# A change to a kernel

A Trainium2 kernel in raw Bass for eight cores. Each change is traced through the code before it is run; then its result is given, and at the end why.

## The inputs

From the reference program:

~~~python
D_MODEL = 1024
BATCH = 4
SEQ = 4096
DEPTH = 1
N_Q_HEADS = 16
N_KV_HEADS = 4
HEAD_DIM = 64
Q_WIDTH = N_Q_HEADS * HEAD_DIM
KV_WIDTH = N_KV_HEADS * HEAD_DIM
WINDOW = 128
BLOCK = 128
GMLP_WIDTH = 1024
GMLP_GROUPS = 8
GMLP_GROUP_DIM = GMLP_WIDTH // GMLP_GROUPS
CHUNK = 128
D_FF = 4 * D_MODEL
LN_EPS = 1e-5
DEEPNORM_ALPHA = (2 * DEPTH) ** 0.25
DEEPNORM_BETA = (8 * DEPTH) ** -0.25
IN_SPLITS = (Q_WIDTH, KV_WIDTH, KV_WIDTH, 2 * GMLP_WIDTH, D_MODEL, D_MODEL)
IN_WIDTH = sum(IN_SPLITS)
kernel_name = "hybrid_swa_gmlp_gated_deepnorm"
def setup_inputs(seed: int = 0) -> dict:
    key = jax.random.key(seed)
    ks = jax.random.split(key, 18)
    f32 = jnp.float32
    L = DEPTH
    def nrm(k, shape, s):
        return jax.random.normal(k, shape, f32) * s
    return {
        "x": jax.random.normal(ks[0], (BATCH, SEQ, D_MODEL), f32),
        "w_in": nrm(ks[1], (L, D_MODEL, IN_WIDTH), D_MODEL ** -0.5),
        "b_in": nrm(ks[2], (L, IN_WIDTH), 0.02),
        "attn_sinks": nrm(ks[3], (L, N_Q_HEADS), 0.5),
        "gmlp_ln_g": 1.0 + nrm(ks[4], (L, GMLP_WIDTH), 0.05),
        "gmlp_ln_b": nrm(ks[5], (L, GMLP_WIDTH), 0.02),
        "gmlp_w_s": nrm(ks[6], (L, GMLP_GROUPS, CHUNK, CHUNK), CHUNK ** -0.5),
        "gmlp_b_s": 1.0 + nrm(ks[7], (L, GMLP_GROUPS, CHUNK), 0.1),
        "w_branch_attn": nrm(ks[8], (L, Q_WIDTH, D_MODEL), Q_WIDTH ** -0.5),
        "w_branch_gmlp": nrm(ks[9], (L, GMLP_WIDTH, D_MODEL), GMLP_WIDTH ** -0.5),
        "w_out": nrm(ks[10], (L, D_MODEL, D_MODEL), DEEPNORM_BETA * D_MODEL ** -0.5),
        "ln1_g": 1.0 + nrm(ks[11], (L, D_MODEL), 0.05),
        "ln1_b": nrm(ks[12], (L, D_MODEL), 0.02),
        "w_up": nrm(ks[13], (L, D_MODEL, D_FF), D_MODEL ** -0.5),
        "w_down": nrm(ks[14], (L, D_FF, D_MODEL), DEEPNORM_BETA * D_FF ** -0.5),
        "ln2_g": 1.0 + nrm(ks[15], (L, D_MODEL), 0.05),
        "ln2_b": nrm(ks[16], (L, D_MODEL), 0.02),
    }
~~~

## The kernel

This version passes the check below. Parts that the changes do not touch are left out, as marked.

~~~python
import contextlib
import numpy as np
import concourse.bass as bass
import concourse.mybir as mybir
from concourse.bass_utils import run_bass_kernel_spmd
F32 = mybir.dt.float32
BF16 = mybir.dt.bfloat16
AF = mybir.ActivationFunctionType
ALU = mybir.AluOpType
AX = mybir.AxisListType
D = 1024
SEQ = 4096
BATCH = 4
NCORES = 8
TOK = 2048
NB = 8
G = NB * 128
NG = TOK // G
NSLOT = 6
ALPHA = 2.0 ** 0.25
EPS = 1e-5
IN_W = 5632
DFF = 4096
NEG = -1.0e30
class Buf:
    __slots__ = ("name", "last_w", "readers")
    def __init__(self, name):
        self.name = name
        self.last_w = None
        self.readers = []
class Op:
    __slots__ = ("eng", "fn", "deps", "dma", "chan", "ndma", "signal", "ev_sem", "ev_val", "cost", "table", "alt")
    def __init__(self, eng, fn, dma, chan, ndma):
        self.eng = eng
        self.fn = fn
        self.deps = set()
        self.dma = dma
        self.chan = chan
# ... lines 39 to 45 left out
ENGS = ("pe", "act", "dve", "pool", "sp")
class Prog:
    def __init__(self, nc, same_engine_sync=True):
        self.nc = nc
        self.ops = {e: [] for e in ENGS}
        self.same_engine_sync = same_engine_sync
    def op(self, eng, fn, reads=(), writes=(), dma=False, chan=None, ndma=1):
        o = Op(eng, fn, dma, chan, ndma)
        for b in reads:
            if b.last_w is not None:
                o.deps.add(b.last_w)
        for b in writes:
            if b.last_w is not None:
                o.deps.add(b.last_w)
            for r in b.readers:
                o.deps.add(r)
        for b in reads:
            b.readers.append(o)
        for b in writes:
            b.last_w = o
            b.readers = []
        o.deps.discard(o)
        if dma:
            if chan is None:
                chan = (list(writes) + list(reads))[0]
            o.chan = chan
        self.ops[eng].append(o)
        return o
    @staticmethod
    def alias_after(new_bufs, old_bufs):
        acc = []
        for b in old_bufs:
            if b.last_w is not None:
                acc.append(b.last_w)
            acc += b.readers
        for nb in new_bufs:
            nb.readers = nb.readers + acc
# ... lines 83 to 137 left out
    def build(self, final_waits=()):
# ... lines 139 to 165 left out
        with contextlib.ExitStack() as st:
            esem = {e: st.enter_context(nc.semaphore("s_" + e)) for e in ENGS if e != "sp"}
            csem = {id(c): st.enter_context(nc.semaphore("c_%d" % i)) for i, c in enumerate(chans)}
# ... lines 169 to 206 left out
            def _(eng):
                run("pe", eng)
            @block.scalar
            def _(eng):
                run("act", eng)
            @block.vector
            def _(eng):
                run("dve", eng)
            @block.gpsimd
            def _(eng):
                run("pool", eng)
            @block.sync
            def _(eng):
                run("sp", eng, tail=final_waits)
def build_program():
    nc = bass.Bass("TRN2", target_bir_lowering=False)
    def din(name, shape):
        return nc.dram_tensor(name, list(shape), F32, kind="ExternalInput").ap()
    NW = 33
# ... lines 226 to 238 left out
    amask0_d = din("amask0", [128, 256])
    ident_d = din("ident", [128, 128])
    y_d = nc.dram_tensor("y", [TOK, D], F32, kind="ExternalOutput").ap()
    with contextlib.ExitStack() as st:
        def sb(name, shape, dt=F32):
            return st.enter_context(nc.sbuf_tensor(name, list(shape), dt))
        P = Prog(nc)
        xT = sb("xT_s", [128, 8 * (G + 128)], BF16)
        xp = {"h": xT[:, 0:1024].rearrange("p (k t) -> p k t", k=8),
              0: xT[:, 1024:5120].rearrange("p (k t) -> p k t", k=8), 1: xT[:, 5120:9216].rearrange("p (k t) -> p k t", k=8)}
        reg1 = sb("reg1", [128, 8192], F32)
        reg2 = sb("reg2", [128, 2, 8, 512], BF16)
        reg3 = sb("reg3", [128, 2, 8, 512], BF16)
        reg4 = sb("reg4", [128, 2, 8, 512], BF16)
        VW = 66
        KD = 4 * (G + 128)
        regK = sb("regK", [128, KD + (NB + 1) * 4 * VW], BF16)
        ring = [sb("ring%d" % i, [128, 4096], BF16) for i in range(NSLOT)]
        scr = sb("scr", [128, 12, 512], F32)
        lnbuf = sb("lnbuf", [128, 2, 1024], F32)
        Cg = sb("Cg", [128, 8, 128], F32)
        wsTb = sb("wsTb", [128, 8, 128], BF16)
        masks = sb("masks", [128, 2, 256], F32)
        ablk = sb("ablk", [128, 2, 4, 256], BF16)
        bcol = sb("bcol_s", [128, 52])
        hgate = sb("hgate", [128, 16])
        brow = sb("brow_s", [128, 256])
        identb = sb("identb", [128, 128], BF16)
        sinks = sb("sinks_s", [128, 16])
        negsink = sb("negsink", [128, 16])
        negsk4 = sb("negsk4", [128, 4])
        mhalf = sb("mhalf", [128, 1])
        NST = 4
        lst = sb("lst", [128, NST, 16])
        fin = sb("fin", [128, 24])
        B_fin = Buf("fin")
        amx = sb("amx", [128, 3, 8])
        bes = sb("bes", [128, 3, 32])
        den = sb("den", [128, 2, 8])
        ps = st.enter_context(nc.psum_tensor("ps", [128, 8, 512], F32))
        r1b = reg1[:].bitcast(BF16)
        uT = r1b[:, 8192:16384].rearrange("p (e t) -> p e t", e=8)
        vln = r1b[:, 0:8192].rearrange("p (b f) -> p b f", b=NB)
        mixb = reg1[:].rearrange("p (h e t) -> p h e t", h=2, e=8)
        x1 = reg1[:].rearrange("p (b f) -> p b f", b=NB)
        sgT = reg2
        x1T = reg2
        attnT = reg3
        qT = reg4
        mixT = reg4
        hreg = [reg3, reg4]
        kdT = regK[:, 0:KD].rearrange("p (h t) -> p h t", h=4)
        Vaug = regK[:, KD:].rearrange("p (b h w) -> p b h w", b=NB + 1, h=4)
        rK32 = regK[:, 0:6144].bitcast(F32)
        xres = [rK32[:, i * 1024:(i + 1) * 1024] for i in range(3)]
        bzv = rK32[:, 0:1024]
        B_ps = [Buf("ps%d" % i) for i in range(8)]
        B_h = [Buf("h%d" % i) for i in range(12)]
        B_ring = [[Buf("ring%d" % i)] for i in range(NSLOT)]
        B_st = [Buf("st%d" % i) for i in range(NST)]
        B_amx = [Buf("amx%d" % i) for i in range(3)]
        B_bes = [Buf("bes%d" % i) for i in range(3)]
        B_den = [Buf("den%d" % i) for i in range(2)]
        B_ablk = [Buf("ablk%d" % i) for i in range(2)]
        B_ln = Buf("ln")
        C = {n: Buf(n) for n in ("bcol", "hgate", "brow", "ident", "sinks", "wsT", "tril", "Cg", "wsTb", "masks", "mhalf", "ones", "warm")}
        def h2(i):
            return scr[:, i:i + 2, :].rearrange("p a n -> p (a n)"), [B_h[i], B_h[i + 1]]
        def h1(i):
            return scr[:, i, :], [B_h[i]]
        cyc = {}
        def rot(name, n):
            v = cyc.get(name, 0)
            cyc[name] = (v + 1) % n
            return v
        pool = {"banks": list(range(8)), "i": 0}
        def set_banks(banks):
            pool["banks"] = banks
            pool["i"] = 0
        spb = {"i": 0}
        def sbank():
            spb["i"] ^= 1
            return 6 + spb["i"]
        def bank():
            b = pool["banks"][pool["i"] % len(pool["banks"])]
            pool["i"] += 1
            return b
        def bank2():
            while pool["banks"][pool["i"] % len(pool["banks"])] % 2:
                pool["i"] += 1
            b = bank()
            bank()
            return b
        def flat2(b):
            return ps[:, b:b + 2, :].rearrange("p b n -> p (b n)")
        def timed(o, cost, table=None):
            o.cost = cost
            o.table = table
            return o
        def width(ap):
            n = 1
            for d_ in ap.shape[1:]:
                n *= d_
            return n
        def dve_cost(ap):
            return 0.17 + width(ap) / 940.0
        def tt(out, in0, in1, op, R, W, eng="dve"):
            return timed(P.op(eng, lambda e: e.tensor_tensor(out=out, in0=in0, in1=in1, op=op), reads=R, writes=W), dve_cost(out))
        def stt(out, in0, scalar, in1, op0, op1, R, W):
            return timed(P.op("dve", lambda e: e.scalar_tensor_tensor(out=out, in0=in0, scalar=scalar, in1=in1, op0=op0, op1=op1),
                              reads=R, writes=W), dve_cost(out))
        def ts(out, in0, s1, op0, R, W, s2=None, op1=None):
            if op1 is None:
                return timed(P.op("dve", lambda e: e.tensor_scalar(out=out, in0=in0, scalar1=s1, scalar2=None, op0=op0), reads=R, writes=W), dve_cost(out))
            return timed(P.op("dve", lambda e: e.tensor_scalar(out=out, in0=in0, scalar1=s1, scalar2=s2, op0=op0, op1=op1), reads=R, writes=W),
                         0.17 + width(out) / 1500.0)
        def act(out, in_, func, R, W, bias=0.0, scale=1.0):
            tab = "gelu" if func == AF.Gelu_apprx_tanh else "exp" if func == AF.Exp else None
            return timed(P.op("act", lambda e: e.activation(out=out, in_=in_, func=func, bias=bias, scale=scale), reads=R, writes=W),
                         0.28 + width(out) / 1120.0, tab)
        def either(out, in_, R, W, bias=None):
            func, b_ = (AF.Copy, 0.0) if bias is None else (AF.Identity, bias)
            o = timed(P.op("act", lambda e: e.activation(out=out, in_=in_, func=func, bias=b_, scale=1.0), reads=R, writes=W),
                      0.28 + width(out) / 1120.0)
            if bias is None:
                o.alt = (lambda e: e.tensor_copy(out=out, in_=in_), 0.17 + width(out) / 1500.0)
            else:
                o.alt = (lambda e: e.tensor_scalar(out=out, in0=in_, scalar1=bias, scalar2=None, op0=ALU.add), dve_cost(out))
            return o
        def cp(out, in_, R, W):
            return timed(P.op("dve", lambda e: e.tensor_copy(out=out, in_=in_), reads=R, writes=W), 0.17 + width(out) / 1500.0)
        def ld(dst, src, W, after=()):
            o = timed(P.op("sp", lambda e: e.dma_start(out=dst, in_=src), writes=W, dma=True), width(dst) / 600.0)
            o.deps.update(after)
            return o
        def mm8(out, lhs, rhs, R, W):
            pairs = [(lhs(k), rhs(k)) for k in range(8)]
            def f(e):
                r = None
                for k, (a, b) in enumerate(pairs):
                    r = e.matmul(out, lhsT=a, rhs=b, start=(k == 0), stop=(k == 7))
                return r
            return timed(P.op("pe", f, reads=R, writes=W), 8 * 0.216 * width(out) / 512)
        stream = []
        for g in range(NG):
            stream += [(g, "zv", 0), (g, "zv", 1), (g, "zu", 0), (g, "zu", 1), (g, "kv", 0), (g, "q", 0), (g, "q", 1)]
            stream += [(g, "gb", i) for i in range(4)]
            stream += [(g, "ga", i) for i in range(4)]
            stream += [(g, "o", 0), (g, "o", 1)]
# ... lines 388 to 391 left out
        def ring_pump():
            while rs["free"] and rs["next"] < len(stream):
                cid, i = stream[rs["next"]], rs["next"] % NW
                rs["next"] += 1
                s = rs["free"].pop(0)
                rs["where"][cid] = s
                new = Buf("ringn")
                Prog.alias_after([new], B_ring[s])
                B_ring[s] = [new]
                timed(P.op("pool", (lambda i, s: lambda e: e.dma_start(out=ring[s][:, :], in_=wst_d[i]))(i, s), writes=[new], dma=True,
                           chan=ring_chan[s]), 6.7)
        ring_chan = [Buf("ringc%d" % i) for i in range(NSLOT)]
        def acquire(cid):
            ring_pump()
            s = rs["where"][cid]
            return ring[s], B_ring[s]
        def w8(cid):
            s, b = acquire(cid)
            return s[:, :].rearrange("p (k n) -> p k n", k=8), b
        def w8p(cid, hf):
            s, b = acquire(cid)
            return s[:, hf * 2048:(hf + 1) * 2048].rearrange("p (k n) -> p k n", k=8), b
        def release(cid):
            s = rs["where"].pop(cid)
            rs["free"].append(s)
            ring_pump()
        B_x = {"h": [Buf("xh")], 0: [Buf("x0_%d" % i) for i in range(4)], 1: [Buf("x1")]}
        def load_x(g, part):
            src = xh_d[g] if part == "h" else xt_d[2 * g + part]
            timed(P.op("pool", lambda e: e.dma_start(out=xp[part].rearrange("p k t -> p (k t)"), in_=src),
                       writes=B_x[part], dma=True, chan=B_x[part][0]), 1.7 if part == "h" else 6.7)
        B_bzv = Buf("bzv")
        B_cst = Buf("cst")
# ... lines 425 to 443 left out
        B_ring[0] = [Buf("r0_%d" % i) for i in range(8)]
        def first(dst, src, i, n, B):
            timed(P.op("pool", lambda e: e.dma_start(out=dst[:, i * n:(i + 1) * n], in_=src[:, i * n:(i + 1) * n]),
                       writes=[B[i]], dma=True), 1.75 * n / 1024)
# ... lines 448 to 458 left out
        def fb(e):
            e.matmul(ps[:, 6, :], lhsT=ones1, rhs=rowz[:, 0:512], start=True, stop=True)
            return e.matmul(ps[:, 7, :], lhsT=ones1, rhs=rowz[:, 512:1024], start=True, stop=True)
# ... lines 462 to 468 left out
        ones = r3f[:, 1280:1344].bitcast(BF16)
        B_tri, B_idf = Buf("tri"), Buf("idf")
        def load_consts(after):
            ld(t2, trilT_d[:, :], [B_tri], after)
            ld(t01, wsT_d.rearrange("p g t -> p (g t)"), [B_cst], after)
            ld(idf, ident_d[:, :], [B_idf], after)
            ld(Cg[:].rearrange("p g t -> p (g t)"), bs_d[:, :], [C["Cg"]], after)
        def load_more_consts(after):
            ld(brow[:], brow_d[:, :], [C["brow"]], after)
            ld(masks[:, 0, :], amask_d[:, :], [C["masks"]], after)
            ld(sinks[:], sinks_d[:, :], [C["sinks"]], after)
            ld(masks[:, 1, :], amask0_d[:, :], [C["masks"]], after)
        def prepare_consts():
            tt(wsTb[:], t01.rearrange("p (g t) -> p g t", g=8), t2.unsqueeze(1).broadcast_to([128, 8, 128]), ALU.mult,
               [B_cst, B_tri], [C["wsTb"]])
            cp(identb[:], idf, [B_idf], [C["ident"]])
            P.op("dve", lambda e: e.memset(ones, 1.0), writes=[C["ones"]])
        def spatial_bias():
            b = bank2()
            def fC(e):
                e.matmul(ps[:, b, :], lhsT=ones, rhs=wsTb[:, 0:4, :].rearrange("p g t -> p (g t)"), start=True, stop=True)
                return e.matmul(ps[:, b + 1, :], lhsT=ones, rhs=wsTb[:, 4:8, :].rearrange("p g t -> p (g t)"), start=True, stop=True)
            timed(P.op("pe", fC, reads=[C["ones"], C["wsTb"]], writes=[B_ps[b], B_ps[b + 1]]), 0.45)
            for gi in range(8):
                stt(Cg[:, gi, :], ps[:, b + gi // 4, (gi % 4) * 128:(gi % 4 + 1) * 128], bcol[:, 40 + gi:41 + gi], Cg[:, gi, :],
                    ALU.mult, ALU.add, [B_ps[b + gi // 4], C["bcol"], C["Cg"]], [C["Cg"]])
        def prepare_sinks():
            ts(negsink[:], sinks[:], -1.0, ALU.mult, [C["sinks"]], [C["sinks"]])
            P.op("dve", lambda e: e.tensor_reduce(out=negsk4[:], in_=negsink[:].rearrange("p (h j) -> p h j", h=4), axis=AX.X, op=ALU.min),
                 reads=[C["sinks"]], writes=[C["sinks"]])
        def load_ln(idx, after=()):
            ld(lnbuf[:], lnrep_d[:, 2 * idx:2 * idx + 2, :], [B_ln], after)
        def ln_stats(src, R, eps, halves=(0, 1), s=None):
            if s is None:
                s = rot("st", NST)
            t, b = lst[:, s, :], B_st[s]
            for h in halves:
                timed(P.op("dve", (lambda h: lambda e: e.bn_stats(out=t[:, h * 6:h * 6 + 6], in_=src[:, h * 512:(h + 1) * 512]))(h), reads=R, writes=[b]), 0.79)
            if 1 in halves:
                timed(P.op("dve", lambda e: e.bn_aggr(out=t[:, 12:14], in_=t[:, 0:12]), reads=[b], writes=[b]), 0.31)
                ts(t[:, 14:15], t[:, 13:14], eps, ALU.add, [b], [b])
                timed(P.op("pool", lambda e: e.tensor_tensor(out=t[:, 15:16], in0=t[:, 14:15], in1=mhalf[:, 0:1], op=ALU.pow),
                           reads=[b, C["mhalf"]], writes=[b]), 1.3)
            return s
        def pipeline(n, stages, skew, hook=None):
            for t in range(n + max(skew)):
                for fn, sk in zip(stages, skew):
                    if 0 <= t - sk < n:
                        fn(t - sk)
                if hook is not None:
                    hook(t)
        out_ops = []
        def group(g, prev, bzv_buf):
# ... lines 522 to 541 left out
            def zv_evac(blk, b2):
                zt, bzt = h2(6 + 2 * rot("zt", 3))
                tt(zt, flat2(b2), bzv, ALU.add, [B_ps[b2], B_ps[b2 + 1], B_bzv], bzt)
                act(zt, zt, AF.Gelu_apprx_tanh, bzt, bzt)
                zc[blk] = (zt, bzt)
            def zv_A(blk):
                b2 = bank2()
                xb4, xs = xp[blk // 4], slice(blk % 4 * 128, blk % 4 * 128 + 128)
                mm8(ps[:, b2, :].rearrange("p (h n) -> p h n", h=2), lambda k: xb4[:, k, xs], lambda k: wz[0][:, k, :, :], bz0 + B_x[blk // 4], [B_ps[b2]])
                mm8(ps[:, b2 + 1, :], lambda k: xb4[:, k, xs], lambda k: wz[1][:, k, :], bz1 + B_x[blk // 4], [B_ps[b2 + 1]])
                zv_evac(blk, b2)
            def zv_B(blk):
                zt, bzt = zc[blk]
                zc[blk] = (zt, bzt, ln_stats(zt, bzt, EPS))
            def zv_C(blk):
                zt, bzt, s = zc[blk]
                t = lst[:, s, :]
                ts(vln[:, blk, :], zt, t[:, 12:13], ALU.subtract, bzt + [B_st[s]], [B_vln[blk]], t[:, 15:16], ALU.mult)
            def zv_part(th, half, kps, quarter=None):
                for kp in kps:
                    def fz(e, kp=kp):
                        r = None
                        for k in (2 * kp, 2 * kp + 1):
                            for b4 in range(4):
                                lhs, out = xp[th][:, k, b4 * 128:b4 * 128 + 128], ps[:, 4 * half + b4, :]
                                if quarter is not None:
                                    r = e.matmul(out[:, quarter * 256:quarter * 256 + 256], lhsT=lhs, rhs=wz0[:, k, quarter, :], start=(k == 0), stop=(k == 7))
                                elif half == 0:
                                    r = e.matmul(out.rearrange("p (h n) -> p h n", h=2), lhsT=lhs, rhs=wz0[:, k, :, :], start=(k == 0), stop=(k == 7))
                                else:
                                    r = e.matmul(out, lhsT=lhs, rhs=wz1[:, k, :], start=(k == 0), stop=(k == 7))
                        return r
# ... lines 574 to 576 left out
            def zv_take(th, half):
                for b4 in range(4):
                    if half == 0:
                        zc[th * 4 + b4] = h2(4 + 2 * b4)
                    zt, bzt = zc[th * 4 + b4]
                    hs = slice(half * 512, half * 512 + 512)
                    tt(zt[:, hs], ps[:, 4 * half + b4, :], bzv[:, hs], ALU.add, [B_ps[4 * half + b4], B_bzv], [bzt[half]])
                    if half == 1:
                        act(zt, zt, AF.Gelu_apprx_tanh, bzt, bzt)
# ... lines 586 to 613 left out
            def zu(e_, th):
                w, bw = w8((g, "zu", e_ // 4))
                b = bank()
                mm8(ps[:, b, :], lambda k: w[:, k, (e_ % 4) * 128:(e_ % 4 + 1) * 128], lambda k: xp[th][:, k, :],
                    bw + B_x[th], [B_ps[b]])
                act(uT[:, e_, th * 512:(th + 1) * 512], ps[:, b, :], AF.Gelu_apprx_tanh, [B_ps[b], C["bcol"]], [B_uT[e_][th]],
                    bias=bcol[:, 8 + e_:9 + e_])
# ... lines 621 to 623 left out
                def f(e):
                    r = None
                    for b4 in range(4):
                        r = e.matmul(ps[:, b, b4 * 128:(b4 + 1) * 128], lhsT=vln[:, th * 4 + b4, gi * 128:(gi + 1) * 128], rhs=wsTb[:, gi, :],
                                     start=True, stop=True)
                    return r
# ... lines 630 to 634 left out
            for e_ in range(8):
                for th in range(2):
                    zu(e_, th)
                    if rest and e_ * 2 + th >= 2:
                        rest.pop(0)()
                if e_ % 4 == 3:
                    release((g, "zu", e_ // 4))
# ... lines 642 to 645 left out
            B_V = [Buf("V") for _ in range(NB + 2)]
            B_kv = [b_ for row in B_kd for b_ in row] + B_V
            Prog.alias_after(B_kv, [B_bzv])
            wkv, bkv = w8((g, "kv", 0))
            for c_ in range(2):
                for ip, (part, t0, n) in enumerate((("h", 0, 128), (0, 128, 512), (1, 640, 512))):
                    b = bank()
                    mm8(ps[:, b, 0:n], lambda k: wkv[:, k, c_ * 128:(c_ + 1) * 128], lambda k: xp[part][:, k, :], bkv + B_x[part], [B_ps[b]])
                    for half in range(2):
                        hk = 2 * c_ + half
                        pr = slice(half * 64, half * 64 + 64)
                        po = slice(64 - half * 64, 128 - half * 64)
                        for i, pd in enumerate((pr, po)):
                            act(kdT[pd, hk, t0:t0 + n], ps[pr, b, 0:n], AF.Identity, [B_ps[b], C["bcol"]], [B_kd[hk][ip + 3 * i]], bias=bcol[pr, 48 + hk:49 + hk])
                if c_ == 0:
                    for e_ in (4, 5):
                        for th in range(2):
                            spatial(e_, th)
            P.op("pool", lambda e: e.memset(Vaug[:, :, :, 64:65], 1.0), writes=[B_V[NB + 1]])
            for b0 in (0, 1, 3, 5, 7):
                if b0 in (1, 5):
                    for th in range(2):
                        spatial(6 + b0 // 5, th)
                nb_ = 1 if b0 == 0 else 2
                b = bank()
                def fv(e, b0=b0, nb_=nb_, b=b):
                    r = None
                    for i in range(nb_):
                        src, c0 = (xp["h"], 0) if b0 == 0 else (xp[(b0 - 1) // 4], (b0 + i - 1) % 4 * 128)
                        for k in range(8):
                            r = e.matmul(ps[:, b, i * 256:(i + 1) * 256], lhsT=src[:, k, c0:c0 + 128], rhs=wkv[:, k, 256:512],
                                         start=(k == 0), stop=(k == 7))
                    return r
                timed(P.op("pe", fv, reads=bkv + (B_x["h"] if b0 == 0 else B_x[0] if b0 < 5 else B_x[1]), writes=[B_ps[b]]), 0.87 * nb_)
                tt(Vaug[:, b0:b0 + nb_, :, 0:64], ps[:, b, 0:nb_ * 256].rearrange("p (b h d) -> p b h d", b=nb_, h=4),
                   brow[:].rearrange("p (h d) -> p h d", h=4).unsqueeze(1).broadcast_to([128, nb_, 4, 64]), ALU.add,
                   [B_ps[b], C["brow"]], B_V[b0:b0 + nb_])
            release((g, "kv", 0))
            B_q = [[Buf("q") for _ in range(2)] for _ in range(8)]
            B_at = [Buf("at0"), Buf("at1")]
            if prev is None:
                Prog.alias_after(B_at, [B_cst, B_tri, B_idf, C["ones"]])
            else:
                for th in range(2):
                    Prog.alias_after([B_at[th]], prev["h"][0][th])
                    Prog.alias_after([b_[th] for b_ in B_q], prev["h"][1][th])
            B_mb = [[Buf("mb") for _ in range(2)] for _ in range(8)]
            for th in range(2):
                Prog.alias_after([m[th] for m in B_mb], B_vln if th == 0 else [b for u in B_uT for b in u])
            B_mT = [Buf("mT0"), Buf("mT1")]
            gate = {}
            def q_unit(e_, th):
                w, bw = w8((g, "q", e_ // 4))
                b = bank()
                mm8(ps[:, b, :], lambda k: w[:, k, (e_ % 4) * 128:(e_ % 4 + 1) * 128], lambda k: xp[th][:, k, :],
                    bw + B_x[th], [B_ps[b]])
                either(qT[:, th, e_, :], ps[:, b, :], [B_ps[b], C["bcol"]], [B_q[e_][th]], bcol[:, e_:e_ + 1])
            def gate_unit(kind, e_, th):
                w, bw = w8p((g, kind, e_ // 2), 0)
                b = bank()
                mm8(ps[:, b, :], lambda k: w[:, k, (e_ % 2) * 128:(e_ % 2 + 1) * 128], lambda k: xp[th][:, k, :],
                    bw + B_x[th], [B_ps[b]])
                tg, btg = h1(9 + rot("tg", 3))
                c0 = (0 if kind == "ga" else 8) + e_
                act(tg, ps[:, b, :], AF.Tanh, [B_ps[b], C["hgate"]], btg, bias=hgate[:, c0:c0 + 1], scale=0.5)
                gate[kind, e_, th] = (tg, btg)
            def branch_unit(kind, e_, th):
                w, bw = w8p((g, kind, e_ // 2), 1)
                b = bank()
                src, bs_ = (sgT, B_sg[th]) if kind == "gb" else (attnT, B_at[th])
                mm8(ps[:, b, :], lambda k: w[:, k, (e_ % 2) * 128:(e_ % 2 + 1) * 128], lambda k: src[:, th, k, :], bw + [bs_], [B_ps[b]])
                tg, btg = gate.pop((kind, e_, th))
                if kind == "gb":
                    stt(mixb[:, th, e_, :], tg, 1.0, ps[:, b, :], ALU.add, ALU.mult, btg + [B_ps[b]], [B_mb[e_][th]])
                else:
                    stt(tg, tg, 1.0, ps[:, b, :], ALU.add, ALU.mult, btg + [B_ps[b]], btg)
                    tt(mixT[:, th, e_, :], tg, mixb[:, th, e_, :], ALU.add, btg + [B_mb[e_][th]], [B_mT[th]])
            if prev is None:
                prepare_sinks()
            for e_ in range(8):
                q_unit(e_, 0)
            dense = []
            qs = [lambda e_=e_: q_unit(e_, 1) for e_ in range(8)]
            def rel(cid):
                return lambda: release(cid)
            gbs = []
            for e_ in range(8):
                for th in range(2):
                    gbs.append([lambda e_=e_, th=th: gate_unit("gb", e_, th)])
                    gbs.append([lambda e_=e_, th=th: branch_unit("gb", e_, th)])
                if e_ % 2 == 1:
                    gbs[-1].append(rel((g, "gb", e_ // 2)))
            gas = []
            for e_ in range(8):
                gas.append([lambda e_=e_: gate_unit("ga", e_, 0)])
                gas.append([lambda e_=e_: branch_unit("ga", e_, 0)])
            for i, q_ in enumerate(qs):
                dense.append([q_] if i < 7 else [q_, rel((g, "q", 0)), rel((g, "q", 1))])
                dense.append(gbs.pop(0))
            dense += gbs
            set_banks([5, 6, 7])
            units = [(th, hk, b) for th in range(2) for hk in range(4) for b in range(4)]
            NU = len(units)
            cx = [dict() for _ in units]
            def att_S(t):
                th, hk, bb = units[t]
                blk = th * 4 + bb
                def f(e):
                    r = None
                    for cb in range(2):
                        for b_ in range(2):
                            hq = hk * 4 + cb * 2 + b_
                            base = (hq % 2) * 64
                            r = e.matmul(ps[:, b_, cb * 256:(cb + 1) * 256], lhsT=qT[base:base + 64, th, hq // 2, bb * 128:(bb + 1) * 128],
                                         rhs=kdT[base:base + 64, hk, blk * 128:blk * 128 + 256], start=True, stop=True)
                    return r
                P.op("pe", f, reads=[B_q[2 * hk][th], B_q[2 * hk + 1][th]] + B_kd[hk], writes=[B_ps[0], B_ps[1]]).cost = 0.5
                ms, bms = h2(2 * rot("ms", 2))
                mi = 1 if (g == 0 and blk == 0) else 0
                ai = (t // 4) % 3
                mx = amx[:, ai, :]
# ... lines 767 to 771 left out
                stt(mx[:, 4 + bb:5 + bb], mx[:, bb:bb + 1], -0.125, negsk4[:, hk:hk + 1], ALU.mult, ALU.min, [B_amx[ai], C["sinks"]], [B_amx[ai]])
                pt, bpt = h1(4 + rot("P", 3))
                p16 = pt.bitcast(BF16)
                act(p16, ms, AF.Exp, bms + [B_amx[ai]], bpt, bias=mx[:, 4 + bb:5 + bb], scale=0.125)
                cx[t].update(p16=p16, bpt=bpt)
                if bb == 3:
                    bt = bes[:, ai, :]
                    P.op("pool", lambda e: e.tensor_tensor(
                        out=bt[:, 0:16].rearrange("p (b j) -> p b j", b=4), in0=negsink[:, hk * 4:hk * 4 + 4].unsqueeze(1).broadcast_to([128, 4, 4]),
                        in1=mx[:, 4:8].unsqueeze(2).broadcast_to([128, 4, 4]), op=ALU.subtract), reads=[B_amx[ai], C["sinks"]], writes=[B_bes[ai]])
                    act(bt[:, 16:32], bt[:, 0:16], AF.Exp, [B_bes[ai]], [B_bes[ai]], scale=-1.0)
            def att_T(t):
                c = cx[t]
                b = 2 + rot("ptb", 2)
                PTp = ps[:, b, :].bitcast(BF16).rearrange("p (j c q) -> p j c q", j=4, c=2)
                def f(e):
                    r = None
                    for j in range(4):
                        pj = (j % 2) * 2 + j // 2
                        for cc in range(2):
                            r = e.transpose(out=PTp[:, j, cc, :], in_=c["p16"][:, pj * 256 + cc * 128:pj * 256 + (cc + 1) * 128], identity=identb[:])
                    return r
                timed(P.op("pe", f, reads=c["bpt"] + [C["ident"]], writes=[B_ps[b]]), 0.45)
                pts, bpts = h1(7 + rot("PT", 2))
                c["pts"] = pts.bitcast(BF16).rearrange("p (j c q) -> p j c q", j=4, c=2)
                c["bpts"] = bpts
                either(pts.bitcast(BF16), ps[:, b, :].bitcast(BF16), [B_ps[b]], bpts)
            def att_V(t):
                th, hk, bb = units[t]
                blk = th * 4 + bb
                c = cx[t]
                Ov = ps[:, 4, 0:512].rearrange("p (j w) -> p j w", w=128)
                def f(e):
                    r = None
                    for j in range(4):
                        for cc in range(2):
                            r = e.matmul(Ov[:, j, 0:65], lhsT=c["pts"][:, j, cc, :], rhs=Vaug[:, blk + cc, hk, 0:65], start=(cc == 0), stop=(cc == 1))
                    return r
                timed(P.op("pe", f, reads=c["bpts"] + [B_V[blk], B_V[blk + 1], B_V[NB + 1]], writes=[B_ps[4]]), 0.25)
                c["Ov"] = Ov
            def att_C(t):
                th, hk, bb = units[t]
                c = cx[t]
                ai = (t // 4) % 3
                di = t % 2
                d = den[:, di, :]
                Ov = c["Ov"]
                tt(d[:, 0:4], Ov[:, :, 64:65].rearrange("p j o -> p (j o)"), bes[:, ai, 16 + bb * 4:20 + bb * 4], ALU.add, [B_ps[4], B_bes[ai]], [B_den[di]])
                P.op("dve", lambda e: e.reciprocal(out=d[:, 4:8], in_=d[:, 0:4]), reads=[B_den[di]], writes=[B_den[di]])
                bi = (t // 4) % 2
                tt(ablk[:, bi, bb, :].rearrange("p (j d) -> p j d", j=4), Ov[:, :, 0:64], d[:, 4:8].unsqueeze(2).broadcast_to([128, 4, 64]), ALU.mult,
                   [B_ps[4], B_den[di]], [B_ablk[bi]])
            def att_A(t):
                th, hk, bb = units[t]
                if bb != 3:
                    return
                bi = (t // 4) % 2
                b = 2 + rot("ptb", 2)
                AT = ps[:, b, :].bitcast(BF16).rearrange("p (e q) -> p e q", e=2)
                def f(e):
                    r = None
                    for e2 in range(2):
                        for b4 in range(4):
                            r = e.transpose(out=AT[:, e2, b4 * 128:(b4 + 1) * 128], in_=ablk[:, bi, b4, e2 * 128:(e2 + 1) * 128], identity=identb[:])
                    return r
                timed(P.op("pe", f, reads=[B_ablk[bi], C["ident"]], writes=[B_ps[b]]), 0.45)
                either(attnT[:, th, 2 * hk:2 * hk + 2, :], AT, [B_ps[b]], [B_at[th]])
            SK = 5
            NT = NU + SK
            todo = dense + gas
            per = len(dense + gas[:6]) / NT
            done = 0
            for t in range(NT):
                if 0 <= t - 4 < NU:
                    att_C(t - 4)
                if t < NU:
                    att_S(t)
                nxt = min(int(round((t + 1) * per)), len(todo))
                part = todo[done:nxt]
# ... lines 851 to 861 left out
                        f_()
                if 0 <= t - 3 < NU:
                    att_V(t - 3)
                if t == NU:
                    for th in range(2):
                        Prog.alias_after([B_mT[th]], [b_[th] for b_ in B_q])
            todo = todo[done:]
            B_xr = [Buf("xr%d" % i) for i in range(3)]
            Prog.alias_after(B_xr, B_kv)
            B_x1 = [Buf("x1_%d" % b) for b in range(NB)]
            B_x1T = [Buf("x1T%d" % b) for b in range(NB)]
            Prog.alias_after(B_x1T, B_sg)
            load_ln(0, [B_at[0].last_w])
            def load_xres(blk):
                row0 = g * G + blk * 128
                ld(xres[blk % 3], x_d[row0:row0 + 128, :], [B_xr[blk % 3]])
            for blk in range(3):
                load_xres(blk)
            set_banks(list(range(8)))
            for it in todo:
                for f_ in it:
                    f_()
            Prog.alias_after(B_x1[0:4], [m[0] for m in B_mb])
            oc = [dict() for _ in range(NB)]
            def o_A(blk):
                th, bb = blk // 4, blk % 4
                b2 = bank2()
                for half in range(2):
                    w, bw = w8((g, "o", half))
                    mm8(ps[:, b2 + half, :], lambda k: mixT[:, th, k, bb * 128:(bb + 1) * 128], lambda k: w[:, k, :], bw + [B_mT[th]], [B_ps[b2 + half]])
                r1, br1 = h2(2 * rot("r1", 3))
                stt(r1, xres[blk % 3], 2.0 * ALPHA, flat2(b2), ALU.mult, ALU.add, [B_xr[blk % 3], B_ps[b2], B_ps[b2 + 1]], br1)
                if blk + 3 < NB:
                    load_xres(blk + 3)
                oc[blk] = (r1, br1, ln_stats(r1, br1, 4.0 * EPS))
            def ln_affine(r, br, s, out, bout):
                t = lst[:, s, :]
                stt(r, r, t[:, 12:13], lnbuf[:, 0, :], ALU.subtract, ALU.mult, br + [B_st[s], B_ln], br)
                stt(out, r, t[:, 15:16], lnbuf[:, 1, :], ALU.mult, ALU.add, br + [B_st[s], B_ln], bout)
            def o_B(blk):
                r1, br1, s = oc[blk]
                ln_affine(r1, br1, s, x1[:, blk, :], [B_x1[blk]])
            def o_K(blk):
                xb, bxb = h1(6 + rot("xb", 3))
                either(xb.bitcast(BF16), x1[:, blk, :], [B_x1[blk]], bxb)
                oc[blk] = (xb.bitcast(BF16), bxb)
            def o_C(blk):
                th, bb = blk // 4, blk % 4
                xb, bxb = oc[blk]
                b = bank()
                XT = ps[:, b, :].bitcast(BF16).rearrange("p (e t) -> p e t", e=8)
                def f(e):
                    r = None
                    for e_ in range(8):
                        r = e.transpose(out=XT[:, e_, :], in_=xb[:, e_ * 128:(e_ + 1) * 128], identity=identb[:])
                    return r
                timed(P.op("pe", f, reads=bxb + [C["ident"]], writes=[B_ps[b]]), 0.45)
                either(x1T[:, th, :, bb * 128:(bb + 1) * 128], XT, [B_ps[b]], [B_x1T[blk]])
            B_hT = [[[Buf("hT") for _ in range(2)] for _ in range(16)] for _ in range(2)]
            def up_unit(fh, fi, th):
                fidx = fh * 16 + fi
                w, bw = w8((g, "up", fidx // 4))
                b = bank()
                mm8(ps[:, b, :], lambda k: w[:, k, (fidx % 4) * 128:(fidx % 4 + 1) * 128], lambda k: x1T[:, th, k, :], bw + B_x1T[th * 4:th * 4 + 4], [B_ps[b]])
                sq, bsq = h1(9 + rot("sq", 3))
                act(sq, ps[:, b, :], AF.Square, [B_ps[b]], bsq)
                stt(hreg[fi // 8][:, th, fi % 8, :], ps[:, b, :], 0.0, sq, ALU.is_gt, ALU.mult, [B_ps[b]] + bsq, [B_hT[fh][fi][th]])
            for e_ in range(8):
                gate_unit("ga", e_, 1)
                if 2 <= e_ < 6:
                    o_K(e_ - 2)
                branch_unit("ga", e_, 1)
                if e_ % 2 == 1:
                    release((g, "ga", e_ // 2))
                if 0 <= e_ < 4:
                    o_A(e_)
                if 1 <= e_ < 5:
                    o_B(e_ - 1)
                if 3 <= e_ < 7:
                    o_C(e_ - 3)
            Prog.alias_after(B_x1[4:8], [m[1] for m in B_mb])
            if g + 1 < NG:
                load_x(g + 1, 0)
                load_x(g + 1, 1)
                load_x(g + 1, "h")
            ups = [(fi, th) for th in range(2) for fi in range(16)]
            for th in range(2):
                Prog.alias_after([B_hT[0][fi][th] for fi in range(8)], [B_at[th]])
            Prog.alias_after([B_hT[0][fi][0] for fi in range(8, 16)], [B_mT[0]])
            for t in range(4, 12):
                if t < 10:
                    for _ in range(2):
                        up_unit(0, *ups.pop(0))
                if t < NB:
                    o_A(t)
                    if t == 7:
                        release((g, "o", 0))
                        release((g, "o", 1))
                        Prog.alias_after([B_hT[0][fi][1] for fi in range(8, 16)], [B_mT[1]])
                if 0 <= t - 5 < 4 and t >= 5:
                    o_B(t - 1)
                    o_K(t - 1)
                if t >= 10:
                    for _ in range(2):
                        up_unit(0, *ups.pop(0))
                if 4 <= t - 3 < NB:
                    o_C(t - 3)
            B_bzn = None
            if g + 1 < NG:
                B_bzn = Buf("bzv")
                Prog.alias_after([B_bzn], B_xr)
                ld(bzv, bzv_d[:, :], [B_bzn])
            def mlp(fh, ups):
                if fh == 1:
                    ups = [(fi, th) for fi in range(16) for th in range(2)]
                    for fi in range(16):
                        for th in range(2):
                            Prog.alias_after([B_hT[1][fi][th]], [B_hT[0][fi][th]])
                    load_ln(1)
                for fi, th in ups:
                    up_unit(fh, fi, th)
                    if fi % 4 == 3 and th == 1:
                        release((g, "up", fh * 4 + fi // 4))
                dsl = [acquire((g, "dn", fh * 4 + i)) for i in range(4)]
                wd = [s[:, :].rearrange("p (f n) -> p f n", f=4) for s, _ in dsl]
                dc = [dict() for _ in range(NB)]
                def dmm(blk, b2, quarter, halves):
                    th, bb = blk // 4, blk % 4
                    def f(e):
                        r = None
                        for fi in range(quarter * 4, quarter * 4 + 4):
                            for half in halves:
                                r = e.matmul(ps[:, b2 + half, :], lhsT=hreg[fi // 8][:, th, fi % 8, bb * 128:(bb + 1) * 128],
                                             rhs=wd[quarter][:, fi % 4, half * 512:(half + 1) * 512], start=(fi == 0), stop=(fi == 15))
                        return r
                    o = P.op("pe", f, reads=dsl[quarter][1] + [B_hT[fh][fi][th] for fi in range(quarter * 4, quarter * 4 + 4)],
                             writes=[B_ps[b2 + h] for h in halves])
                    o.cost = 0.864 * len(halves)
                def dcol(blk, bk, c0, n):
                    th, bb = blk // 4, blk % 4
                    def f(e):
                        r = None
                        for fi in range(16):
                            r = e.matmul(ps[:, bk, 0:n], lhsT=hreg[fi // 8][:, th, fi % 8, bb * 128:(bb + 1) * 128],
                                         rhs=wd[fi // 4][:, fi % 4, c0:c0 + n], start=(fi == 0), stop=(fi == 15))
                        return r
                    timed(P.op("pe", f, reads=[b_ for _, bs_ in dsl for b_ in bs_] + [B_hT[fh][fi][th] for fi in range(16)], writes=[B_ps[bk]]),
                          16 * 0.216 * n / 512)
                def d_A(blk):
# ... lines 1011 to 1075 left out
        P.build(final_waits=out_ops)
    mybir.codegen_inst_isa_subclasses(nc)
    return nc
def _rep(v, n=128):
    return np.ascontiguousarray(np.broadcast_to(np.asarray(v, np.float32)[None], (n,) + tuple(np.shape(v))))
# ... lines 1081 to 1107 left out
    ident = f(np.eye(128, dtype=np.float32))
    def tile(w, c0, n):
        return np.transpose(w[:, c0:c0 + n].reshape(-1, 128, n), (1, 0, 2)).reshape(128, -1)
# ... lines 1111 to 1127 left out
        bi, half = c // 2, c % 2
# ... lines 1129 to 1146 left out
        bi, half = c // 2, c % 2
# ... lines 1148 to 1150 left out
~~~

## The check

Each version is built for the chip and then run in the instruction-level simulator with its race detector on. The run must end, and the outputs must be finite and agree with the reference within bounds. A version can fail by a data race, a semaphore race, a deadlock, NaN or inf, wrong values, a read of memory that it has not written, or a refusal by the build. The simulator fills memory that was never written with NaN and refuses most reads of bytes that still belong to an earlier tile.

## Change 1, to the kernel above

~~~diff
--- before.py
+++ after.py
@@ -259,7 +259,7 @@
         Cg = sb("Cg", [128, 8, 128], F32)
         wsTb = sb("wsTb", [128, 8, 128], BF16)
         masks = sb("masks", [128, 2, 256], F32)
-        ablk = sb("ablk", [128, 2, 4, 256], BF16)
+        ablk = sb("ablk", [128, 2, 2, 4, 128], BF16)
         bcol = sb("bcol_s", [128, 52])
         hgate = sb("hgate", [128, 16])
         brow = sb("brow_s", [128, 256])
@@ -282,7 +282,7 @@
         mixb = reg1[:].rearrange("p (h e t) -> p h e t", h=2, e=8)
         x1 = reg1[:].rearrange("p (b f) -> p b f", b=NB)
         sgT = reg2
-        x1T = reg2
+        x1T = reg2[:].rearrange("p h e t -> p (h e t)").rearrange("p (b e t) -> p b e t", b=NB, e=8)
         attnT = reg3
         qT = reg4
         mixT = reg4
@@ -300,6 +300,7 @@
         B_bes = [Buf("bes%d" % i) for i in range(3)]
         B_den = [Buf("den%d" % i) for i in range(2)]
         B_ablk = [Buf("ablk%d" % i) for i in range(2)]
+        B_tp = [Buf("tp%d" % i) for i in range(2)]
         B_ln = Buf("ln")
         C = {n: Buf(n) for n in ("bcol", "hgate", "brow", "ident", "sinks", "wsT", "tril", "Cg", "wsTb", "masks", "mhalf", "ones", "warm")}
         def h2(i):
@@ -367,6 +368,8 @@
             return o
         def cp(out, in_, R, W):
             return timed(P.op("dve", lambda e: e.tensor_copy(out=out, in_=in_), reads=R, writes=W), 0.17 + width(out) / 1500.0)
+        def turn(dst, src, R, W, chan):
+            timed(P.op("sp", lambda e: e.dma_start_transpose(out=dst, in_=src), reads=R, writes=W, dma=True, chan=chan), 3.1)
         def ld(dst, src, W, after=()):
             o = timed(P.op("sp", lambda e: e.dma_start(out=dst, in_=src), writes=W, dma=True), width(dst) / 600.0)
             o.deps.update(after)
@@ -819,23 +822,16 @@
                 tt(d[:, 0:4], Ov[:, :, 64:65].rearrange("p j o -> p (j o)"), bes[:, ai, 16 + bb * 4:20 + bb * 4], ALU.add, [B_ps[4], B_bes[ai]], [B_den[di]])
                 P.op("dve", lambda e: e.reciprocal(out=d[:, 4:8], in_=d[:, 0:4]), reads=[B_den[di]], writes=[B_den[di]])
                 bi = (t // 4) % 2
-                tt(ablk[:, bi, bb, :].rearrange("p (j d) -> p j d", j=4), Ov[:, :, 0:64], d[:, 4:8].unsqueeze(2).broadcast_to([128, 4, 64]), ALU.mult,
+                tt(ablk[:, bi, :, bb, :].rearrange("p e (j d) -> p e j d", j=2), Ov[:, :, 0:64].rearrange("p (e j) d -> p e j d", e=2),
+                   d[:, 4:8].rearrange("p (e j) -> p e j", e=2).unsqueeze(3).broadcast_to([128, 2, 2, 64]), ALU.mult,
                    [B_ps[4], B_den[di]], [B_ablk[bi]])
             def att_A(t):
                 th, hk, bb = units[t]
                 if bb != 3:
                     return
                 bi = (t // 4) % 2
-                b = 2 + rot("ptb", 2)
-                AT = ps[:, b, :].bitcast(BF16).rearrange("p (e q) -> p e q", e=2)
-                def f(e):
-                    r = None
-                    for e2 in range(2):
-                        for b4 in range(4):
-                            r = e.transpose(out=AT[:, e2, b4 * 128:(b4 + 1) * 128], in_=ablk[:, bi, b4, e2 * 128:(e2 + 1) * 128], identity=identb[:])
-                    return r
-                timed(P.op("pe", f, reads=[B_ablk[bi], C["ident"]], writes=[B_ps[b]]), 0.45)
-                either(attnT[:, th, 2 * hk:2 * hk + 2, :], AT, [B_ps[b]], [B_at[th]])
+                turn(attnT[:, th, 2 * hk:2 * hk + 2, :].rearrange("p e (b q) -> p (e b) q", b=4),
+                     ablk[:, bi].rearrange("p e b c -> p (e b c)"), [B_ablk[bi]], [B_at[th]], B_tp[0])
             SK = 5
             NT = NU + SK
             todo = dense + gas
@@ -908,37 +904,28 @@
             def o_C(blk):
                 th, bb = blk // 4, blk % 4
                 xb, bxb = oc[blk]
-                b = bank()
-                XT = ps[:, b, :].bitcast(BF16).rearrange("p (e t) -> p e t", e=8)
-                def f(e):
-                    r = None
-                    for e_ in range(8):
-                        r = e.transpose(out=XT[:, e_, :], in_=xb[:, e_ * 128:(e_ + 1) * 128], identity=identb[:])
-                    return r
-                timed(P.op("pe", f, reads=bxb + [C["ident"]], writes=[B_ps[b]]), 0.45)
-                either(x1T[:, th, :, bb * 128:(bb + 1) * 128], XT, [B_ps[b]], [B_x1T[blk]])
+                turn(x1T[:, blk], xb, bxb, [B_x1T[blk]], B_tp[1])
             B_hT = [[[Buf("hT") for _ in range(2)] for _ in range(16)] for _ in range(2)]
             def up_unit(fh, fi, th):
                 fidx = fh * 16 + fi
                 w, bw = w8((g, "up", fidx // 4))
                 b = bank()
-                mm8(ps[:, b, :], lambda k: w[:, k, (fidx % 4) * 128:(fidx % 4 + 1) * 128], lambda k: x1T[:, th, k, :], bw + B_x1T[th * 4:th * 4 + 4], [B_ps[b]])
+                mm8(ps[:, b, :].rearrange("p (a t) -> p a t", a=4), lambda k: w[:, k, (fidx % 4) * 128:(fidx % 4 + 1) * 128],
+                    lambda k: x1T[:, th * 4:th * 4 + 4, k, :], bw + B_x1T[th * 4:th * 4 + 4], [B_ps[b]])
                 sq, bsq = h1(9 + rot("sq", 3))
                 act(sq, ps[:, b, :], AF.Square, [B_ps[b]], bsq)
                 stt(hreg[fi // 8][:, th, fi % 8, :], ps[:, b, :], 0.0, sq, ALU.is_gt, ALU.mult, [B_ps[b]] + bsq, [B_hT[fh][fi][th]])
             for e_ in range(8):
+                if e_ < 4:
+                    o_A(e_)
                 gate_unit("ga", e_, 1)
-                if 2 <= e_ < 6:
-                    o_K(e_ - 2)
+                if 1 <= e_ < 5:
+                    o_B(e_ - 1)
+                    o_K(e_ - 1)
+                    o_C(e_ - 1)
                 branch_unit("ga", e_, 1)
                 if e_ % 2 == 1:
                     release((g, "ga", e_ // 2))
-                if 0 <= e_ < 4:
-                    o_A(e_)
-                if 1 <= e_ < 5:
-                    o_B(e_ - 1)
-                if 3 <= e_ < 7:
-                    o_C(e_ - 3)
             Prog.alias_after(B_x1[4:8], [m[1] for m in B_mb])
             if g + 1 < NG:
                 load_x(g + 1, 0)
@@ -948,24 +935,19 @@
             for th in range(2):
                 Prog.alias_after([B_hT[0][fi][th] for fi in range(8)], [B_at[th]])
             Prog.alias_after([B_hT[0][fi][0] for fi in range(8, 16)], [B_mT[0]])
-            for t in range(4, 12):
-                if t < 10:
-                    for _ in range(2):
-                        up_unit(0, *ups.pop(0))
+            for t in range(4, 9):
                 if t < NB:
                     o_A(t)
                     if t == 7:
                         release((g, "o", 0))
                         release((g, "o", 1))
                         Prog.alias_after([B_hT[0][fi][1] for fi in range(8, 16)], [B_mT[1]])
-                if 0 <= t - 5 < 4 and t >= 5:
+                for _ in range(1 + t % 2):
+                    up_unit(0, *ups.pop(0))
+                if t >= 5:
                     o_B(t - 1)
                     o_K(t - 1)
-                if t >= 10:
-                    for _ in range(2):
-                        up_unit(0, *ups.pop(0))
-                if 4 <= t - 3 < NB:
-                    o_C(t - 3)
+                    o_C(t - 1)
             B_bzn = None
             if g + 1 < NG:
                 B_bzn = Buf("bzv")
~~~

### Trace

**Step 1. The diff, in order.**
- `ablk` becomes `[128, 2, 2, 4, 128]`, indexed (bi, e, bb, c), with the size unchanged.
- `x1T` becomes a view of `reg2` indexed (blk, e, t).
- `B_tp` adds two Bufs, used only as DMA channels.
- `turn` adds an sp DMA transpose with an explicit `chan`.
- `att_C` writes the new `ablk` order.
- `att_A` drops 8 PE transposes, a bank from 2/3 and an evacuation, and uses `turn(..., B_tp[0])`.
- `o_C` drops its bank and evacuation and uses `turn(..., B_tp[1])`.
- `up_unit` reads a `[128, 4, 128]` moving operand.
- The two output loops are reordered, and the second stops at t=8.

**Step 2. Does the `ablk` layout still give the right attnT?** Heads j=0,1 go to e=0 and j=2,3 to e=1, each at c = (j%2)*64+d. The input flattens to (e b c), eight 128-column pieces. Piece (e,b) transposed lands at `attnT[:, th, 2hk+e, b*128+q]`. The removed code put `ablk[:, bi, b4, e2*128...]` in that place, so the values match. In `att_C`, output, PSUM input and scale are all `[128,2,2,64]`. The output merges to 2x128, and PSUM supplies only one tensor input, so the operands are legal.

**Step 3. Is the new `x1T` consistent?** Block blk covers elements blk*1024 to blk*1024+1023. `o_C` writes 8x128 there. `up_unit` reads blocks 4*th to 4*th+3 at feature chunk k, which makes 4x128 = 512 columns and matches the `a=4` output view in one bank. Blocks 0 to 3 occupy `reg2`'s first half and 4 to 7 its second. `Prog.alias_after(B_x1T, B_sg)` puts every block after both halves' old users.

**Step 4. Is the DMA transpose legal?** Source and destination are SBUF and bf16, with 128 partitions. The Trainium skill's DMA page requires a two-byte dtype, an SBUF destination, a partition count that is a multiple of 16, and HWDGE. The issuer is sp. Block offsets are 2048 bytes, so 32-byte alignment holds relative to the tensor. All transposes printed here come from sp, one stream, so the two-stream corruption does not arise. The pool loads do not transpose.

**Step 5. Does the first reordered loop starve the ring?** At e_=0 the held chunks are ga 0..3 and o 0,1, six slots of six. The old order also ran `o_A(0)` before the first ga release at e_=1. `o_A(0)` therefore finds its weights without a release. r1 takes h 0..5, xb takes h 6..8 and tg takes h 9..11. `o_B(0)` at e_=1 follows `o_A(0)`, and `o_B(3)` at e_=4 closes the half. x1 blocks 0..3 are aliased after mixb half 0, whose ga readers ran in `todo`.

**Step 6. The second loop.** The unit counts for t=4..8 are 1,2,1,2,1, so 7 units, fi 0..6 with th=0. They need `B_x1T[0:4]`, written by e_=4. up chunks 0 and 1 follow the ga releases. The remainder passes to `mlp(0, ups)`. `o_C(7)` runs at t=8, before any th=1 unit, and the alias for fi 8..15 with th=1 is set at t=7. No unit is lost.

**Step 7. Are transposes on `B_tp[1]` ordered with each other?** `P.op` adds dependencies only from `reads` and `writes`. The branch `if dma:` only stores `o.chan = chan`; `B_tp` is never in reads or writes. `o_C(0)` reads h6 and writes `B_x1T[0]`, `o_C(1)` uses h7 and `B_x1T[1]`, and `o_C(2)` uses h8 and `B_x1T[2]`. No Buf is common, so none of the three waits for another to complete.
`csem = {id(c): ...}` gives one semaphore per channel, so all three increment the same one, each by 16: the totals are 16, 32 and 48.
In between, `o_K(1)` depends on `x1[:, 1, :]` and h7, not on the transpose of block 0. Sharing the sp queue does not order completions: the DMA page says completion is not FIFO per issuing engine.

**Step 8. Is there a waiter on an intermediate count?** `o_K(3)` takes xb slot 0 again, h6. It writes `B_h[6]`, whose reader is the transpose `o_C(0)`. In the first group its wait is for the first increment set, 16. By then transposes 1 and 2 can be in flight on the same semaphore, and their partial engine increments can fill the 16. The DMA page describes exactly this: two DMAs in flight on one semaphore let an early threshold pass before the first has landed. A consequence is `o_K(3)` overwriting h6 while transpose 0 still reads it. `up_unit` for th=0 waits for all four blocks, so at the full 64 it would be sound if no later transpose had been issued. No Buf orders transpose 4 after that wait either.

**Step 9. Is `B_tp[0]` different?** Within one th, each transpose writes `B_at[th]`, so `last_w` chains hk 0..3 at 16, 32, 48, 64. At the boundary, th=0 hk=3 reads `ablk[1]` and writes `B_at[0]`, while th=1 hk=0 reads `ablk[0]` and writes `B_at[1]`. `att_C(16)` waits for the hk=2 reader of `ablk[0]`, not hk=3. The fifth transpose can therefore overlap the fourth. The ga branches on `B_at[0]` and `att_C(20)` on `ablk[1]` wait for 64, which the fifth can help reach.

**Step 10. How do older channels avoid this?** `ld` defaults to `writes[0]`, so every reuse is chained by `last_w`. `ring_chan[s]` is explicit, but `Prog.alias_after([new], B_ring[s])` puts the new load after the previous load and its readers. `load_x` has `B_x[part][0]` in its writes. The printed channels therefore carry one DMA at a time, while `B_tp` has no such chain. Build and schedule are partly left out; whether they chain operations of one channel is not shown.

**Step 11. Other hazards of the removed blocks.** Banks 2 and 3 are now alternated by `att_T` alone, and B_ps still tracks reuse. The sp queue holds `load_xres` and transposes, whose dependencies all point backward in program order, so no cycle appears. `load_ln(0, [B_at[0].last_w])` now depends on a DMA, which has an event too.

**Step 12. Weighing.** Layouts, shapes, ring slots and loop counts hold. The fault that stands is the shared completion semaphore: unordered transposes increment `B_tp[0]` and `B_tp[1]` while others wait for intermediate counts. The boundary case in attention is met first, and the `o_C` case is wider. A race on `h6` data would follow from the same ambiguous wait. The forecast is a semaphore race, with doubt left only for a channel chain in unprinted lines.

Verdict before the run: it fails with a semaphore race (chance of passing: 30 in 100).

### Result

The version failed with a semaphore race.

~~~text
SemaphoreRace: DVE (I-8284) waits for semaphore $141 c_37 >= 64, which can be met by SP (I-10482) (incremented it to 64) and also by SP (I-10484) (incremented it to 80): on hardware the wait may pass after either.
~~~

## Trying a fix

Step 9 found this fault at the boundary of the halves: DVE I-8284, likely `att_C(20)`, waits for c_37 >= 64. SP I-10482, the fourth transpose on `B_tp[0]`, should supply it, but the unchained fifth, I-10484, ends at 80. Step 7's `B_tp[1]` has the same slip; both need chaining in `turn`.

~~~diff
--- before.py
+++ after.py
@@ -370,5 +370,5 @@
             return timed(P.op("dve", lambda e: e.tensor_copy(out=out, in_=in_), reads=R, writes=W), 0.17 + width(out) / 1500.0)
         def turn(dst, src, R, W, chan):
-            timed(P.op("sp", lambda e: e.dma_start_transpose(out=dst, in_=src), reads=R, writes=W, dma=True, chan=chan), 3.1)
+            timed(P.op("sp", lambda e: e.dma_start_transpose(out=dst, in_=src), reads=R, writes=W + [chan], dma=True, chan=chan), 3.1)
         def ld(dst, src, W, after=()):
             o = timed(P.op("sp", lambda e: e.dma_start(out=dst, in_=src), writes=W, dma=True), width(dst) / 600.0)
~~~

With `chan` among the writes, `last_w` makes each transpose depend on the previous one of its channel, across halves and groups. The increment to 80 then comes after those that reach 64, so every intermediate wait is unambiguous. No storage or semaphore is added, and the new dependencies point backward, so no cycle should arise. Left are the unprinted scheduling and wait code and a fault that the first one hid, perhaps in the values. Chance of passing: 80 in 100.

The patched version passed the check.

The run confirms that chaining each channel clears the race and exposes no second fault in the check; the version was not run on a chip. It cures the fault: on one channel with waits for intermediate counts, this chain gives the order that the rule asks for. The price is that the block transposes on `B_tp[1]` lose their overlap with each other; a channel for each `xb` slot might keep it. No run tested that channel alone. "the fourth transpose on `B_tp[0]`" is only likely: block 3 on `B_tp[1]` also ends at 64, and `o_K(6)` may wait for it on DVE.

## Why change 1 failed

The rule is that a DMA's increment which a `>=` wait does not count must be ordered after that wait or after the increments that the wait counted. Its ground is on the Trainium skill's DMA page: two DMAs in flight on one semaphore can fill a threshold before the earlier one has landed. So a chip is exposed too: `ablk[1]` could be rewritten while it is still being read (not run).

Before the change these blocks were transposed on PE, with no DMA channel, so completion was not counted on a shared DMA semaphore.

The trace in hindsight. Steps 7 to 9 decided it and hold; step 9 also gave the count that appears in the result. The recount holds: 16 per transpose, `ablk` slot 1 for units 12 to 15, and 1+2+1+2+1 = 7 up units. Step 10 left open whether unprinted build or schedule lines chain operations of one channel; the result shows that nothing there ordered the reported pair. Step 11's claim that no cycle appears rests on the partly unprinted schedule, and the patched version built and ran with still more dependencies. The message names no Buf, so the printed lines do not tell step 8's `B_tp[1]` from `B_tp[0]` in it, and the patched version chains both.

To carry over. When a DMA is given an explicit completion channel, check that each new DMA on it is ordered after the previous one has completed, or after every wait on that semaphore that does not count it. That order has to come from the buffers it reads and writes or from an explicit dependency. Look hardest where the destination Buf or the rotating source slot changes, because the channel and the issuing queue give no such order.
